# A change to a kernel

A Trainium2 kernel in raw Bass. Each change is traced through the code before it is run; then its result is given, and at the end why.

## The inputs

From the reference program:

~~~python
D_MODEL = 1024
BATCH = 1
SEQ = 512
DEPTH = 2
GRID_W = 64
CHUNK = 128
EPS = 1e-6
MIX_WIDTH = D_MODEL
RET_HEADS = 8
RET_DH = (MIX_WIDTH // 2) // RET_HEADS
RET_WIDTH = RET_HEADS * RET_DH
ROPE_BASE = 10000.0
NA_HEADS = 8
NA_DH = (MIX_WIDTH // 2) // NA_HEADS
NA_WIDTH = NA_HEADS * NA_DH
NA_WIN_R = 8
NA_WIN_C = 16
NA_QBLK = 16
AB_IN_DIM = 4 * RET_WIDTH + 3 * NA_WIDTH
SSD_INNER = 2 * D_MODEL
SSD_HEADDIM = 64
SSD_HEADS = SSD_INNER // SSD_HEADDIM
SSD_GROUPS = 4
SSD_HPG = SSD_HEADS // SSD_GROUPS
SSD_STATE = 128
SSD_CONV = 5
SSD_XBC = SSD_INNER + 2 * SSD_GROUPS * SSD_STATE
SSD_IN_DIM = SSD_INNER + SSD_XBC + 2 * SSD_HEADS
FFN_DIM = 2816
FFN_CONV = 3
N_EVEN = (DEPTH + 1) // 2
N_ODD = DEPTH // 2
CHUNK_2 = 64
N_MIXERS = 4
N_A = len(range(0, DEPTH, N_MIXERS))
N_B = len(range(1, DEPTH, N_MIXERS))
N_C = len(range(2, DEPTH, N_MIXERS))
N_D = len(range(3, DEPTH, N_MIXERS))
Q_BLOCK = 128
MLA_HEADS = 16
MLA_NOPE = 64
MLA_ROPE = 32
MLA_V = 64
def setup_inputs(seed=0):
    out = dict(first_inputs(seed))
    for name, value in second_inputs(seed + 1).items():
        if name != "x":
            out[name + "_2"] = value
    return out
def setup_inputs(seed=0):
    import zlib
    import numpy as np
    out = dict(_drawn_inputs(seed))
    spreads = {}
    factors = {'c_conv_b': 2.952,
     'norm_mix_2': 6.07,
     'norm_ffn_2': 3.682,
     'mla_q_norm_2': 8.0,
     'mla_kv_norm_2': 8.0,
     'mla_q_gain_2': 8.0,
     'mla_k_gain_2': 8.0,
     'mlstm_head_norm_2': 8.0}
    for name, (base, spread) in spreads.items():
        noise = np.random.default_rng([zlib.crc32(name.encode()), seed]).standard_normal(out[name].shape)
        drawn = base * np.exp(spread * noise) if base else spread * noise
        out[name] = __import__('jax').numpy.asarray(drawn.astype(out[name].dtype))
    for name, factor in factors.items():
        out[name] = (out[name] * factor).astype(out[name].dtype)
    return out
~~~

## The kernel

This version passes the check below. Parts that the changes do not touch are left out, as marked.

~~~python
import math
from contextlib import ExitStack
import numpy as np
import concourse.bass as bass
from concourse import mybir
F32 = mybir.dt.float32
F32R = mybir.dt.float32r
ALU = mybir.AluOpType
ACT = mybir.ActivationFunctionType
AX = mybir.AxisListType
P = 128
SEQ = 512
DM = 1024
KT = DM // P
# ... lines 15 to 62 left out
TABLE_WORDS = {k: sum(n for _, n in v) for k, v in TABLES.items()}
RPB_READ = 48 * 15
def shape_tables():
# ... lines 66 to 68 left out
    def rotation(half, width, first):
        m = np.zeros((P, width), f)
        for c in range(width):
            if c % (2 * half) < half:
                m[first + c + half, c] = -1.0
            else:
                m[first + c - half, c] = 1.0
# ... lines 76 to 103 left out
    return {k: np.concatenate([t[n].astype(f) for n, _ in v], 1) for k, v in TABLES.items()}
# ... lines 105 to 116 left out
def tiles(eng, lo, hi, group=4):
    trips = (hi - lo) // group
    if trips >= 2:
        with eng.Fori(0, trips) as r:
# ... lines 121 to 125 left out
def build(nc, A, stop=None):
    with ExitStack() as ctx:
        sems = {}
        def sem(name):
            if name not in sems:
                sems[name] = ctx.enter_context(nc.semaphore(name))
            return sems[name]
# ... lines 133 to 157 left out
        over_hn, _ = place("over_hn", 2 * KT * SEQ, at=hn_at)
# ... lines 159 to 165 left out
        bank = [ctx.enter_context(nc.psum_tensor(f"bank{i}", [P, SEQ], F32)) for i in range(8)]
# ... lines 167 to 201 left out
        def ordered(name):
            steps = [0]
            def step(eng, instruction):
                steps[0] += 1
                instruction.then_inc(sem(name), 1)
                eng.wait_ge(sem(name), steps[0])
# ... lines 208 to 256 left out
        def act_split(act, i):
# ... lines 258 to 261 left out
            act.activation(whi[:, slot * BLOCK:(slot + 1) * BLOCK], wraw[:, slot * BLOCK:(slot + 1) * BLOCK],
                           ACT.Copy).then_inc(sem("w_hi"), 1)
        def act_split_quarter(act, i, q):
            at = i % 4 * BLOCK + q * 2 * P
            act.wait_ge(sem(f"w_loaded{i % 4}"), i // 4 * 16 + 16)
            ins = act.activation(whi[:, at:at + 2 * P], wraw[:, at:at + 2 * P], ACT.Copy)
# ... lines 268 to 282 left out
        def dve_split_half(dve, i, part):
            at = i.base % 4 * BLOCK + part * (BLOCK // 2)
# ... lines 285 to 287 left out
            if part:
# ... lines 289 to 311 left out
        POSTED = (1, 2, 3, 4)
# ... lines 313 to 316 left out
        def act_norm(act, n):
            g, g0 = NORM_G[n]
            for m in range(KT):
# ... lines 320 to 324 left out
                else:
                    if n in POSTED and m == 0:
                        act.wait_ge(sem("post_unit"), 10 * n - 8)
                        act.activation(hn_parts(0)[0][:, 0:HALF], xt(0)[:, 0:HALF], ACT.Copy, scale=col(g, g0))
                    act.wait_ge(sem("x_ready"), 8 * (n - 1) + m + 1)
                if n in POSTED and m == 0:
                    act.activation(hn_parts(0)[0][:, HALF:SEQ], xt(0)[:, HALF:SEQ], ACT.Copy, scale=col(g, g0))\
# ... lines 332 to 334 left out
                act.activation(hn_parts(m)[0], xt(m), ACT.Copy, scale=col(g, g0 + m)).then_inc(sem("norm_hi"), 1)
# ... lines 336 to 412 left out
        def pe_up(pe, name, norm, segments, between=None):
            b0 = FIRST[name]
            first = 3 if norm in POSTED else 2
            pe_up_first(pe, b0, norm, (0, 0, 1) if norm in POSTED else (0, 3) if norm else (0, 2))
            if between:
                for m in range(first):
                    between(pe, m)
            for lo, hi, read, more in segments:
                for m in tiles(pe, max(lo, first), hi):
# ... lines 422 to 425 left out
                    for k in range(KT):
                        mm = three(pe, bank[m.base % 4][:, :], w_parts(i, k * P), hn_parts(k), k == 0, k == KT - 1)
                        if m.r is None and m.base == first and k == (1 if norm in POSTED else 3):
# ... lines 429 to 464 left out
        def wait_up(eng, name, m):
            eng.wait_ge(sem("w_used"), m.value(1, FIRST[name] + 1 + extra(FIRST[name])))
        def act_high(act, name, k):
# ... lines 468 to 472 left out
            act.activation(ahi[:, c:c + SEQ], src(k), ACT.Copy).then_inc(sem("a_hi"), 1)
# ... lines 474 to 499 left out
        def pe_down(pe, name, K, d, free):
            b0 = FIRST[name]
            order = BANKS_FREED.get(name, (4, 5, 6, 7, 0, 1, 2, 3))
            def part(k, m):
# ... lines 504 to 507 left out
            for lo, hi in ((2, last),) if name in FIRST_ROWS else ((0, 1), (1, last)):
                for k in tiles(pe, lo, hi):
                    pe.wait_ge(sem("a_lo"), k.value(1, A0[name] + 1))
                    pe.wait_ge(sem("w_lo"), k.value(1, b0 + 1 + extra(b0)))
                    for m in order if lo == 0 else range(KT):
                        if lo == 0:
                            free(pe, m)
                        mm = part(k, m)
                    mm.then_inc(sem("w_used"), 1)
            skew = K - 1 - last
            for s in range(KT + 2 * skew):
# ... lines 519 to 522 left out
                if skew and s < KT:
                    mm = part(At(K - 2), s)
                    if s == KT - 1:
                        mm.then_inc(sem("w_used"), 1)
                if s >= 2 * skew:
                    m = s - 2 * skew
                    part(At(K - 1), m).then_inc(sem("down_done" if m < KT - 1 else "w_used"), 1)
# ... lines 530 to 552 left out
        def wait_down(eng, name, K, d, m):
            if m < KT - 1:
                eng.wait_ge(sem("down_done"), 7 * d + m + 1)
            else:
                eng.wait_ge(sem("w_used"), FIRST[name] + K + extra(FIRST[name]))
# ... lines 558 to 561 left out
        def post_sq(m):
            return over_hn[:, m * SEQ:(m + 1) * SEQ]
# ... lines 564 to 639 left out
        for name_, (_, k_) in D_OF.items():
# ... lines 641 to 696 left out
        def before(*steps):
            return [(q, n) for q, n in steps if 0 <= n < PAIRS]
        USED = pair_counts([s for c in range(PAIRS + 1) for s in before(
            ("a11", c), ("s1", c), ("s3", c - 1), ("s4", c - 1), ("a12", c), *((("s2", c), ("a22", c - 1)) if c == PAIRS - 1 else
                                                                           (("a22", c - 1), ("s2", c))))])
        SPLIT = pair_counts([(q, 0) for q in ("a11", "s1", "a22", "a12")]
                            + [s for c in range(PAIRS) for s in [("s2", c)] + before(
# ... lines 704 to 717 left out
        SUMS = pair_counts([
            ("t3", None), ("t2", None), ("t4", None), ("low t3", None), ("low t1", None), ("s1", 0), ("s2", 0), ("s3", 0),
            ("s4", 0), ("low t2", None), ("s1", 1), ("s2", 1), ("w", 0), ("s3", 1), ("s4", 1), ("low t4", None)]
            + [s for c in range(1, PAIRS + 1) for s in ([("w", c - 1)] if c > 1 else []) + before(
                ("s1", c + 1), ("s2", c + 1)) + [("c", c - 1)] + before(("s3", c + 1), ("s4", c + 1))])
# ... lines 723 to 741 left out
        def wait_block(eng, f, n, second):
            i = first_pair(f) + 2 * n + second
            eng.wait_ge(sem(f"w_loaded{i % 4}"), i // 4 * 16 + 16)
# ... lines 745 to 779 left out
        def act_mlp_up(act, f):
# ... lines 781 to 785 left out
            def token_high(t):
# ... lines 787 to 790 left out
                act.activation(tok_hi[:, token(t)], mT[:, token(t)], ACT.Copy).then_inc(sem("sum_copied"), 1)
            def high(q, n):
# ... lines 793 to 802 left out
                act.activation(quarter_hi(f, q, n), src, ACT.Copy).then_inc(sem("w_hi"), 1)
            def copy_z(n):
# ... lines 805 to 809 left out
                act.activation(pair_bank(n, "z"), pair_bank(n, "x"), ACT.Copy).then_inc(sem("sum_copied"), 1)
# ... lines 811 to 822 left out
            def copy_w(n):
# ... lines 824 to 826 left out
                act.activation(w_copy(n), pair_bank(n, "w"), ACT.Copy).then_inc(sem("sum_copied"), 1)
            for m in range(PLAIN):
                if m == 0:
# ... lines 830 to 832 left out
                    for j in range(4):
                        ins = act.activation(over_a[:, j * SEQ:(j + 1) * SEQ], xt(j), ACT.Copy, scale=col(g, g0 + j))
# ... lines 835 to 1039 left out
        def dve_softplus(dve, k, y, t, stages=(0, 1, 2, 3)):
            u, w, c, r, l = t
            if 0 in stages:
                dve.scalar_tensor_tensor(out=u, in0=y, scalar=-1.0, in1=y, op0=ALU.mult, op1=ALU.min)\
                    .then_inc(sem("sp_neg"), 1)
            if 1 in stages:
                dve.wait_ge(sem("sp_exp"), k + 1)
                dve.tensor_scalar(w, u, 1.0, None, ALU.add).then_inc(sem("sp_w"), 1)
                dve.wait_ge(sem("sp_w"), 2 * k + 1)
                dve_order(dve, dve.tensor_scalar(c, w, 1.0, None, ALU.subtract))
                dve.tensor_tensor(c, u, c, ALU.subtract).then_inc(sem("sp_w"), 1)
            if 2 in stages:
                dve.wait_ge(sem("sp_w"), 2 * k + 2)
                dve.wait_ge(sem("sp_ln"), 2 * k + 2)
                dve_order(dve, dve.tensor_tensor(c, c, r, ALU.mult))
            if 3 in stages:
                dve_order(dve, dve.tensor_tensor(l, l, c, ALU.add))
                dve.scalar_tensor_tensor(out=y, in0=y, scalar=0.0, in1=l, op0=ALU.max, op1=ALU.add)\
                    .then_inc(sem("sp_done"), 1)
                dve.wait_ge(sem("sp_done"), k + 1)
        def act_softplus(act, k, t, stages=(0, 1)):
            u, w, c, r, l = t
            if 0 in stages:
                act.wait_ge(sem("sp_neg"), k + 1)
                act.activation(u, u, ACT.Exp).then_inc(sem("sp_exp"), 1)
            if 1 in stages:
                act.wait_ge(sem("sp_w"), 2 * k + 1)
                act.activation(l, w, ACT.Ln).then_inc(sem("sp_ln"), 1)
                act.wait_ge(sem("sp_ln"), 2 * k + 1)
                act.activation(r, l, ACT.Exp, scale=-1.0).then_inc(sem("sp_ln"), 1)
        def pe_scores(pe, n0, items, n, before):
            before(pe, n)
            it = items[n]
            if it["max_before"]:
                pe.wait_ge(sem("item_max"), n0 + it["max_before"])
            for e in range(2):
                pe.matmul(it["score"][e], it["q"][e], it["k"][e], start=True, stop=True)\
                    .then_inc(sem("item_scored"), 1)
        def turn_at(turn_banks, n, e, w):
            b = turn_banks(n)
            return (bank[b[0]], e * w) if 2 * w <= SEQ else (bank[b[e]], 0)
        def pe_softmax(pe, n0, items, soft, turned, turn_banks, first, before, hook, begun, part=None, turn_ahead=False):
            N = len(items)
            lo, hi = part or (0, N + 3)
            def turn(n):
                w = items[n]["w"]
                first(pe, n)
                if n >= 2:
                    pe.wait_ge(sem("item_turned"), n0 + n - 1)
                for e in range(2):
                    pe.wait_ge(sem("item_normed"), 2 * (n0 + n) + e + 1)
                    out, at = turn_at(turn_banks, n, e, w)
                    for c in range(0, w, P):
                        mm = pe.transpose(out[:, at + c:at + c + P], soft(n, e)[:, c:c + P], ident)
                mm.then_inc(sem("item_transposed"), 1)
            def values(n):
                it = items[n]
                w = it["w"]
                pe.wait_ge(sem("item_turned"), n0 + n + 1)
                it["free"](pe)
                for c in range(w // P):
                    for e in range(2):
                        a = e * w + c * P
                        mm = pe.matmul(it["out"][e], it["v"][e][c], turned(n)[:, a:a + P], start=c == 0, stop=c == w // P - 1)
                mm.then_inc(sem("item_valued"), 1)
            for n in range(lo, hi):
                if begun <= n < N:
                    pe_scores(pe, n0, items, n, before)
                ahead = turn_ahead and n < N
                if ahead and n >= 2:
                    turn(n - 2)
                hook(pe, n, "values")
                if n >= 3:
                    values(n - 3)
                hook(pe, n, "turn")
# ... lines 1115 to 1121 stand in the diff
                if 0 <= n - 2 < N:
                    m = n - 2
                    w = items[m]["w"]
                    act.wait_ge(sem("item_transposed"), n0 + m + 1)
                    if m >= 2:
                        act.wait_ge(sem("item_valued"), n0 + m - 1)
                    if 2 * w <= SEQ:
                        ins = act.activation(turned(m)[:, 0:2 * w], bank[turn_banks(m)[0]][:, 0:2 * w], ACT.Copy)
                    else:
                        for e in range(2):
                            ins = act.activation(turned(m)[:, e * w:e * w + w], bank[turn_banks(m)[e]][:, 0:w], ACT.Copy)
                    ins.then_inc(sem("item_turned"), 1)
                if n < N:
                    w = items[n]["w"]
                    act.wait_ge(sem("item_max"), n0 + n + 1)
# ... lines 1137 to 1144 stand in the diff
            lo, hi = part or (0, N + 1)
            for n in range(lo, hi):
                if n < N:
                    it = items[n]
                    w = it["w"]
                    ready(dve, n)
                    if n >= 3:
                        dve.wait_ge(sem("item_transposed"), n0 + n - 2)
                    for e in range(2):
                        dve.wait_ge(sem("item_scored"), 2 * (n0 + n) + (2 if it["shared"] else e + 1))
                        dve_order(dve, dve.tensor_tensor_reduce(out=soft(n, e)[:, 0:w], in0=it["score"][e], in1=it["bias"][e],
                                                                scale=1.0, scalar=NEG, op0=ALU.add, op1=ALU.max,
                                                                accum_out=stat(2, n, e)))
                    if it["minus"] is None:
                        dve.tensor_scalar(stat(0, n, 0, 2), stat(2, n, 0, 2), -1.0, None, ALU.mult).then_inc(sem("item_max"), 1)
                    else:
                        dve.tensor_tensor(stat(0, n, 0, 2), stat(2, n, 0, 2), it["minus"], ALU.mult).then_inc(sem("item_max"), 1)
                if n >= 1:
                    m = n - 1
                    w = items[m]["w"]
                    dve.wait_ge(sem("item_exp"), 2 * (n0 + m) + 2)
                    dve_order(dve, dve.reciprocal(stat(3, m, 0, 2), stat(1, m, 0, 2)))
                    for e in range(2):
                        dve.tensor_scalar(soft(m, e)[:, 0:w], soft(m, e)[:, 0:w], stat(3, m, e), None, ALU.mult)\
                            .then_inc(sem("item_normed"), 1)
                hook(dve, n)
        def stat(kind, n, e, count=1):
            c = 4 + kind * 4 + n % 2 * 2 + e
            return stats[:, c:c + count]
        RV, RG, NQ, NK, NV = 8, 12, 16, 20, 24
        SHIFT = [0, 64, 128, 192, 256, 320, 384]
        KEY0 = [0, 64, 192, 256]
        vs_ret = over_a
        vs_na = over_hn[:, 3072:3072 + 7 * SEQ]
        ab = {n: arena[:, a:a + w] for (n, w), a in zip(TABLES["ab"], [AB_T[n] for n, _ in TABLES["ab"]])}
        AB_FREE = NA_BIAS + NA_HEADS * RPB_READ
        def ret_table(h):
            w = WIDE - 1
            if h // 2 % 2 == 0:
                return mT[:, 2304 + h % 2 * w:2304 + (h % 2 + 1) * w]
            return over_hn[:, 3072 + 7 * SEQ:3072 + 7 * SEQ + w] if h % 2 == 0 else arena[:, AB_FREE:AB_FREE + w]
        def ret_arg(h):
            return mT[:, 2048 + h % 2 * P:2048 + (h % 2 + 1) * P]
        def ret_probs(s, e):
            a = (s % 2 * 2 + e) * SEQ
            return mT[:, a:a + SEQ]
        def ret_minus(h):
            return stats[:, 20 + h:21 + h]
        def na_soft(n, e):
            a = (2560, 0, 512)[n % 3] + e * 256
            return mT[:, a:a + 256]
        def na_turned(n):
            return mT[:, 3072 + n % 2 * SEQ:3072 + (n % 2 + 1) * SEQ]
        def na_turn_banks(n):
            return (2 + n % 2,)
        def na_table(h, v):
            if h < 4:
                a = h * 768 + v * 256
                return over_hn[:, a:a + 256]
            i = h % 2 * 3 + v
            a = ((0, 4, 1) if h < 6 else (5, 2, 6))[i // 2] * SEQ + i % 2 * 256
            return arena[:, a:a + 256]
        def act_ab_up(act):
            for lo, hi in ((0, 4), (4, 12), (12, 16), (16, 20), (20, 28)):
                for m in tiles(act, lo, hi):
                    if m.base == 0:
                        act_first_split(act, "ab_in", 0)
                    else:
                        act_next(act, "ab_in", m)
                    if lo == 0 and m.base == 3:
                        act_softplus(act, 0, [over_a[:, i * 16:(i + 1) * 16] for i in range(5)])
                    if lo == 12:
                        act.wait_ge(sem("ab_read"), m.value(1, 1))
                        act.activation(tile(m), tile(m), ACT.Silu).then_inc(sem("ret_gate"), 1)
# ... lines 1219 to 1258 left out
        def act_turn_values(act, lo, hi):
            for i in range(lo, hi):
                act.wait_ge(sem("v_banked"), i + 1)
                dst = vs_ret[:, i * SEQ:(i + 1) * SEQ] if i < 4 else vs_na[:, (i - 4) * SEQ:(i - 3) * SEQ]
                act.activation(dst, bank[6 + i % 2][:, :], ACT.Copy).then_inc(sem("v_turned"), 1)
# ... lines 1264 to 1366 left out
        def act_retention(act):
            for j in range(4):
# ... lines 1369 to 1376 left out
                act.activation(tile(RV + j), bank[2 + j % 2][:, :], ACT.Copy).then_inc(sem("ret_out"), 1)
# ... lines 1378 to 1398 left out
                                             op1=ALU.mult).then_inc(sem("gn_done"), 1)
        def gn_act(act, n):
            for j, s in gn_steps(n):
                if s == 0:
                    act.wait_ge(sem("gn_mean"), j + 1)
                    act.activation(tile(RV + j), bank[4][:, :], ACT.Copy).then_inc(sem("gn_centered"), 1)
                if s == 4:
                    act.wait_ge(sem("gn_var"), j + 1)
                    if j:
                        act.wait_ge(sem("gn_done"), j)
                    act_rsqrt(act, bank[5][:, :], rstd[:, :], 1.0, EPS, "gn_rstd")
        def na_free(n):
            j, b = divmod(n, 4)
            def free(pe):
                if n == 0:
                    pe.wait_ge(sem("v_turned"), 11)
                    pe.wait_ge(sem("ret_probs"), 30)
                if b == 0 and j >= 2:
                    pe.wait_ge(sem("na_out"), j - 1)
            return free
        def na_item(n):
            j, b = divmod(n, 4)
            chunks = [SHIFT.index(KEY0[b]), SHIFT.index(KEY0[b] + P)]
            return {"w": 256, "score": [bank[e][:, 0:256] for e in range(2)], "shared": False, "max_before": n,
                    "q": [tile(NQ + j, *rows(e))[:, b * P:(b + 1) * P] for e in range(2)],
                    "k": [tile(NK + j, *rows(e))[:, KEY0[b]:KEY0[b] + 256] for e in range(2)],
                    "bias": [na_table(2 * j + e, (0, 1, 1, 2)[b]) for e in range(2)], "scale": [1.0] * 2, "minus": None,
                    "v": [[vs_na[:, i * SEQ + (2 * j + e) * HD:i * SEQ + (2 * j + e + 1) * HD] for i in chunks] for e in range(2)],
                    "out": [bank[6 + j % 2][rows(e)[0]:rows(e)[1], b * P:(b + 1) * P] for e in range(2)], "free": na_free(n)}
        NA_ITEMS = [na_item(n) for n in range(16)]
        def na_before(pe, n):
            if n == 0:
                pe.wait_ge(sem("ret_probs"), 26)
        def na_first(pe, n):
            if n < 2:
                pe.wait_ge(sem("ret_out"), 3 + n)
        def na_collect(act, n):
            if n % 4 == 3:
                j = n // 4
                act.wait_ge(sem("item_valued"), n + 1)
                act.activation(tile(NV + j).rearrange("p (r c) -> p c r", r=ROWS),
                               bank[6 + j % 2][:, :].rearrange("p (c r) -> p c r", r=ROWS), ACT.Copy)\
                    .then_inc(sem("na_out"), 1)
        def pool_na_tables(pool):
            pool.wait_ge(sem("tables_loaded"), 16)
            pool.wait_ge(sem("side_loaded"), 16)
            pool.wait_ge(sem("w_used"), FIRST["ab_in"] + 28)
            def squares(j):
                pool.wait_ge(sem("gn_centered"), j + 1)
                if j:
                    pool.wait_ge(sem("gn_var"), j)
                y = tile(RV + j)
                pool.tensor_tensor(sq[:, 0:SEQ], y, y, ALU.mult).then_inc(sem("gn_sq"), 1)
            for h in range(8):
                if h in (4, 6):
                    pool.wait_ge(sem("ret_scored"), 8 * (h // 2))
                for v, shift in enumerate((16, 8, 0)):
                    a = NA_BIAS + h * RPB_READ + shift * 15
                    pool.tensor_tensor(wide(na_table(h, v), [8, SPAN], [1, ROWS]),
                                       wide(arena[:, a:a + 1], [15, SPAN], [1, ROWS]),
                                       wide(ab["namask"][:, v * 256:v * 256 + 1], [8, SPAN], [1, ROWS]), ALU.add)\
                        .then_inc(sem("na_table"), 1)
            for j in range(4):
                squares(j)
        def pe_ab_up(pe):
            def between(pe, m):
                if 16 <= m < 20:
                    pe_turn_value(pe, m - 16)
            pe_up(pe, "ab_in", 0, [(2, 4, None, 0), (4, 16, "ab_read", -3)] + [(m, m + 1, "ab_read", -3) for m in range(16, 28)],
                  between)
        def pe_na(pe, part):
            def hook(pe, n, place):
                if place != "end":
                    return
                gn_pe(pe, n)
# ... lines 1474 to 1480 stand in the diff
                if n in (8, 11, 14, 18):
# ... lines 1482 to 1488 stand in the diff
                if n == 1:
                    dve.wait_ge(sem("ret_valued"), 15)
            def hook(dve, n):
                gn_dve(dve, n)
                if n in (11, 14):
                    dve_low_part(dve, "ab_out", At(n // 3 - 3))
            dve_softmax(dve, 0, NA_ITEMS, na_soft, ready, hook, part)
        def pe_ab(pe):
            pe_retention(pe)
            pe_na(pe, (2, 19))
        def act_ab(act):
            act_retention(act)
            act_na(act, (2, 19))
        def dve_ab(dve):
            dve_retention(dve)
            dve_na(dve, (2, 17))
        def ab_ready(eng, k):
            if k.base < 4:
                eng.wait_ge(sem("gn_done"), k.base + 1)
            else:
                eng.wait_ge(sem("na_out"), k.base - 3)
        def ab_src(k):
            return tile(RV + k.base) if k.base < 4 else tile(NV + k.base - 4)
        def ab_free(pe, m):
            if m == 4:
                pe.wait_ge(sem("gn_centered"), 4)
            if m == 5:
                pe.wait_ge(sem("gn_rstd"), 4)
            if m == 0:
                pe.wait_ge(sem("item_max"), 16)
            if m == 2:
                pe.wait_ge(sem("item_turned"), 16)
            if m >= 6:
                pe.wait_ge(sem("na_out"), m - 3)
        XC, BM, CM = 16, 32, 36
        SSD_FREE = SSD_T["stepF"]
        step_f = arena[:, SSD_T["stepF"]:SSD_T["stepF"] + WIDE]
        step_b = arena[:, SSD_T["stepB"]:SSD_T["stepB"] + WIDE]
        la_s = arena[:, SSD_FREE + 2048:SSD_FREE + 2304]
        bias_s = arena[:, SSD_FREE + 3072:SSD_FREE + 3328]
        behind_s = arena[:, SSD_FREE + 3328:SSD_FREE + 3328 + P]
        ssd_dt, ssd_la, ssd_cs = (tile(i, 0, 64) for i in range(3))
        ssd_tmp = [tile(3 + i, 0, 64) for i in range(5)]
        def ssd_decay(q):
            a = (4 + q % 4 * 2) * SEQ
            return arena[:, a:a + 1024]
        def ssd_row(h, d=0, n=1):
            a = d * SEQ
            if h % 6 < 2:
                return over_a[:, (h % 6) * 1024 + a:(h % 6) * 1024 + a + n * SEQ]
            a += 14 * SEQ if h % 6 == 5 else SSD_FREE + (h % 6 - 2) * 1024
            return arena[:, a:a + n * SEQ]
        def ssd_raised(h, n=1):
            if h < 2:
                return arena[:, (14 + h) * SEQ:(14 + h + n) * SEQ]
            return mT[:, (h % 4) * SEQ:(h % 4 + n) * SEQ]
        def ssd_back(h):
            if h < 2:
                return tile(10 + h)
            return mT[:, (4 + h % 2) * SEQ:(5 + h % 2) * SEQ]
        def ssd_bias(h, t, d):
            a = t * 64 + d * 32 + h
            return bias_s[:, a:a + 1]
        def ssd_x(t):
            return tile(t)
        def ssd_z(j):
            return tile((12, BM, CM, 13)[j % 4])
        def ssd_th(j):
            return mt(6 + j % 2)
        def ssd_rs(j):
            return tile(j.quarter() + (BM + 1))
        def ssd_squares(j):
            return sq[:, SEQ:2 * SEQ] if j % 4 == 1 else sq[:, 0:SEQ]
        Z0 = FIRST["c_in"] + 25
        Z_STEPS = [q for q in range(60) if q % 2 == 0 and q not in (28, 44)]
# ... lines 1564 to 1573 left out
        def c_tiles(eng, lo, hi):
            return map(At, range(lo, hi)) if lo == 1 else tiles(eng, lo, hi)
        def act_c_up(act):
# ... lines 1577 to 1580 left out
            for lo, hi in C_SPANS:
                for m in c_tiles(act, lo, hi):
# ... lines 1583 to 1595 left out
                    if lo == 9 and m.base == 12:
                        act.wait_ge(sem("gates_turned"), 3)
                        act.activation(bias_s, bank[7][:, 0:256], ACT.Copy).then_inc(sem("gates_small"), 1)
# ... lines 1599 to 1659 left out
        def act_dt(act, m):
# ... lines 1661 to 1668 left out
            if m == 7:
                act.wait_ge(sem("gates_turned"), 1)
                act.activation(la_s, bank[5][:, 0:256], ACT.Copy).then_inc(sem("gates_small"), 1)
            if m == 9:
                act.wait_ge(sem("gates_turned"), 2)
                act.activation(ssd_cs[0:32, :], bank[6][0:32, :], ACT.Copy).then_inc(sem("cs_row"), 1)
                act.activation(ssd_cs[32:64, :], bank[6][32:64, :], ACT.Copy, scale=-1.0).then_inc(sem("cs_row"), 1)
# ... lines 1676 to 1695 left out
        def ssd_load(eng, h):
# ... lines 1697 to 1699 left out
            eng.dma_start(dst, src).then_inc(sem(f"decay_loaded{h % 6}"), 16)
# ... lines 1701 to 1809 left out
        def act_copy_x(act, g, i):
# ... lines 1811 to 1813 left out
            act.activation(ssd_x(3 - i), bank[4][:, :], ACT.Copy).then_inc(sem("ssd_x"), 1)
# ... lines 1815 to 1899 left out
        def ssd_ready(eng, k):
            eng.wait_ge(sem("ssd_out"), k.value(1, 1))
# ... lines 1902 to 1915 left out
        def mla_soft(n, e):
            a = (32 + n % 3 * 2 + e) * SEQ
            return arena[:, a:a + SEQ]
        def mla_turned(n):
            a = MLA_T["mmask"] + TABLE_WORDS["mla"] + n % 2 * 1024
            return arena[:, a:a + 1024]
        def mla_turn_banks(n):
# ... lines 1923 to 1931 left out
        def hn_tile(i):
            return over_hn[:, i * SEQ:(i + 1) * SEQ]
# ... lines 1934 to 1939 left out
        q_scale, q_minus = (over_hn[:, 15 * SEQ + i * 64:15 * SEQ + (i + 1) * 64] for i in range(2))
# ... lines 1941 to 1980 left out
        def act_latent_high(act, i):
            a, b, _, n = RMS[i]
            for m in range(a, b):
                act.wait_ge(sem("mla_hn"), m + 1)
                act.activation(latent_parts(m)[0], tile(32 + m), ACT.Copy).then_inc(sem("mla_hi"), 1)
# ... lines 1986 to 2016 left out
        def dve_rotate(dve, x, turned, done):
            dve.tensor_tensor(mla_sin(), turned[:, :], mla["msin"], ALU.mult).then_inc(sem(done), 1)
# ... lines 2019 to 2033 left out
        def wait_proj(eng, i):
            if LAST[i]:
                eng.wait_ge(sem("w_used"), PROJ[i][0] + 1)
            else:
                eng.wait_ge(sem("proj_done"), i + 1 - sum(LAST[:i]))
# ... lines 2039 to 2126 left out
        def act_mla_proj(act):
# ... lines 2128 to 2131 left out
            def read(i):
# ... lines 2133 to 2135 left out
                if kind == "rope":
                    act.activation(q_rope(j), src[:, :], ACT.Copy, scale=col("qgr")).then_inc(sem("rope_read"), 1)
# ... lines 2138 to 2141 left out
                elif kind == "q":
                    for e in range(2):
                        act.activation(tile(2 * j + e, 0, R0), src[e * R0:(e + 1) * R0, :], ACT.Copy,
# ... lines 2145 to 2148 left out
                else:
                    if j >= 2:
                        act.wait_ge(sem("mv_banked"), j - 1)
                    act.activation(mla_v(j), src[:, :], ACT.Copy).then_inc(sem("proj_read"), 1)
            def turned_value(j):
                act.wait_ge(sem("mv_banked"), j + 1)
                act.activation(vs_mla[:, 0:NT * DM].rearrange("p (t c) -> p t c", t=NT)[:, :, j * P:(j + 1) * P],
                               bank[5][:, :].rearrange("p (t c) -> p t c", t=NT), ACT.Copy).then_inc(sem("mv_turned"), 1)
# ... lines 2157 to 2161 left out
            for i in range(len(UNITS) + 2):
# ... lines 2163 to 2170 left out
                if i == 13:
# ... lines 2172 to 2174 left out
                    act.activation(q_minus, q_scale, ACT.Copy, scale=-1.0).then_inc(sem("q_scaled"), 1)
# ... lines 2176 to 2184 left out
                if s < 8:
                    pool.wait_ge(sem("rope_read"), s // 2 * 3 + 2 + s % 2)
                else:
                    pool.wait_ge(sem("krope"), 1)
                other = rope_squares(s // 2, s % 2) if s < 8 else krope_sq()
                pool.tensor_tensor(pair_squares(s), pair_squares(s), other, ALU.add).then_inc(sem("pair_sq"), 1)
        def dve_key(dve, j, heads=(0, 1)):
            dve.wait_ge(sem("head_rsqrt"), j + 1)
            src = bank[UNIT_BANK[12 + 2 * j]]
            for e in heads:
                k, lo, by = tile(16 + 2 * j + e, 0, R1), e * HD, mla_rq(j)
                dve.scalar_tensor_tensor(out=k[0:R0, :], in0=src[lo:lo + HD, :], scalar=col("kgn", 0, lo, lo + HD),
                                         in1=by[lo:lo + HD, :], op0=ALU.mult, op1=ALU.mult)
                ins = dve.tensor_tensor(k[R0:R1, :], krope(lo, lo + MLA_ROPE), by[lo:lo + MLA_ROPE, :], ALU.mult)
            if 1 in heads:
                ins.then_inc(sem("head_normed"), 1)
        def dve_mla_proj(dve):
            def rope(g):
                dve.wait_ge(sem("q_turned"), g + 1 + (g > 0))
                if g == 0:
                    dve.wait_ge(sem("tables_loaded"), 48)
                elif g == 1:
                    dve.wait_ge(sem("krope"), 4)
                else:
                    dve.wait_ge(sem("q_built"), g)
                dve_rotate(dve, q_rope(g), bank[ROPE_BANK[g]], "q_sin")
                dve.wait_ge(sem("q_sin"), g + 1)
                for i, h in enumerate((0, 2, 1, 3)):
                    lo = i * MLA_ROPE
                    ins = dve.tensor_tensor(tile(4 * g + h, R0, R1), q_rope(g)[lo:lo + MLA_ROPE, :], mla_sin()[lo:lo + MLA_ROPE, :],
                                            ALU.add)
                ins.then_inc(sem("q_built"), 1)
            for i in range(len(UNITS) + 2):
                if i in MLA_SPLITS:
                    dve_split(dve, At(PROJ[i][0] + 2))
                if i == 4:
                    dve_latent_norm(dve, 1)
                if 1 <= i <= len(UNITS) and UNITS[i - 1][0] == "rope":
                    rope(UNITS[i - 1][1])
                if i == 2:
                    dve_rope_key(dve, 1)
                if i == 9:
                    dve_latent_low(dve, 1)
                if i == 12:
                    dve.wait_ge(sem("krope"), 4)
                if i in MLA_EARLY:
                    dve_mla_soft(dve, (MLA_EARLY[i], MLA_EARLY[i] + 1))
                if 2 <= i < 28 and UNITS[i - 2][0] == "k":
                    dve_key(dve, UNITS[i - 2][1])
            dve_mla_soft(dve, (3, 4))
            dve_key(dve, 7, (0,))
            dve_mla_soft(dve, (4, 5))
            dve_key(dve, 7, (1,))
        def mla_free(n):
            j, b = divmod(n, 4)
            def free(pe):
                if b == 0:
                    pe.wait_ge(sem("mv_turned"), j + 1 if j != 1 else 8)
                if n == 0:
                    pe.wait_ge(sem("head_normed"), 7)
                if b == 0 and j >= 2:
                    pe.wait_ge(sem("mla_out"), j - 1)
            return free
        def mla_block(n):
            return (n + 1 * (n > 3)) % 4
        def mla_item(n):
            j, b = n // 4, mla_block(n)
            w, heads_, m = (b + 1) * P, (2 * j, 2 * j + 1), 4 * j + b
            apart = n > 4 and b == 0
            score = [bank[3][:, e * P:e * P + w] if apart else bank[e][:, 0:w] for e in range(2)]
            return {"w": w, "score": score, "shared": apart,
                    "max_before": 0 if apart else n - 1 if n > 5 and mla_block(n - 1) == 0 else n,
                    "q": [tile(h, 0, R1)[:, b * P:(b + 1) * P] for h in heads_],
                    "k": [tile(16 + h, 0, R1)[:, 0:w] for h in heads_], "bias": [mla["mmask"][:, SEQ - w:SEQ]] * 2,
                    "scale": [q_scale[:, 2 * m + e:2 * m + e + 1] for e in range(2)], "minus": q_minus[:, 2 * m:2 * m + 2],
# ... lines 2260 to 2272 stand in the diff
                    pe.wait_ge(sem("pair_read"), 8)
                    pe.wait_ge(sem("q_built"), 4)
                if n % 4 == 0:
                    pe.wait_ge(sem("head_normed"), n // 4 + 1)
            def first(pe, n):
                if n == 0:
                    pe.wait_ge(sem("proj_read"), 8)
                if n == 1:
                    pe.wait_ge(sem("head_rsqrt"), 8)
                if n == 2:
                    pe.wait_ge(sem("head_normed"), 6)
                if n == 3:
                    pe.wait_ge(sem("head_normed"), 8)
            def hook(pe, n, place):
                rows_ = {(31, "end"): ((0, 0, 2),), (32, "turn"): ((0, 2, 3), (1, 0, 1)), (33, "values"): ((1, 1, 3),),
# ... lines 2288 to 2301 stand in the diff
                    dve_split_quarter(dve, FIRST["mla_o"] + 1, n - 12)
                if n in (29, 30):
                    dve_low_part(dve, "mla_o", At(n - 29))
            def ready(dve, n):
                if n == 0:
                    dve.wait_ge(sem("q_scaled"), 2)
            dve_softmax(dve, len(NA_ITEMS), MLA_ITEMS, mla_soft, ready, hook, part)
        def pe_mla(pe):
            pe_mla_proj(pe)
            pe_mla_soft(pe, (3, 35))
        def act_mla(act):
            act_mla_proj(act)
            act_mla_soft(act, (3, 35))
        def dve_mla(dve):
            dve_mla_proj(dve)
            dve_mla_soft(dve, (5, 33))
        def mla_ready(eng, k):
            eng.wait_ge(sem("mla_out"), k.value(1, 1))
        def mla_src(k):
            return over_hn[:, k.base * SEQ:(k.base + 1) * SEQ]
        def mla_banks(pe, m):
            n0 = len(NA_ITEMS)
            if m == 0:
                pe.wait_ge(sem("item_max"), n0 + 31)
            if m == 4:
                pe.wait_ge(sem("mla_out"), 7)
            if m == 2:
                pe.wait_ge(sem("item_turned"), n0 + 31)
            if m == 3:
                pe.wait_ge(sem("item_max"), n0 + 32)
            if m == 6:
                pe.wait_ge(sem("item_turned"), n0 + 32)
            if m == 5:
                pe.wait_ge(sem("mla_out"), 8)
        CAP = 15.001
        vs_ml = mT
        bc_ml = arena[:, 32 * SEQ:36 * SEQ]
        ml_g, ml_f, ml_c = (tile(24 + i, 0, NGATE) for i in range(3))
        ml_tmp = [tile(27 + i, 0, NGATE) for i in range(5)]
        ml_small = over_a[:, 3 * SEQ:4 * SEQ]
        g_s, f_s, c_s, w_s = (ml_small[:, i * 144:(i + 1) * 144] if i < 3 else ml_small[:, 432:448] for i in range(4))
        def ml_exp(n):
            return tile(24 + n % 2)
        def ml_clamped(n):
            return tile(31)[:, (n % 2) * P:(n % 2 + 1) * P]
        def ml_qk(n):
            return tile(26)
        def ml_probs(n):
            return tile(27 + n % 2)
        def ml_column(h):
            return tile(36 + h % 2)
        def ml_r(h):
            return tile(29 + h % 2)
        ML_O = 17
        def ml_gate_start(n):
            return {0: 0, 3: 1, 6: 2, 8: 3, 10: 4, 12: 5, 14: 6}.get(n)
        def ml_gate_end(n):
            return {2: 0, 4: 1, 7: 2, 9: 3, 11: 4, 13: 5, 15: 6}.get(n)
        def act_ml_up(act):
            act_first_split(act, "ml_in", 6)
            for m in map(At, range(1, ML_O)):
                act_next(act, "ml_in", m)
                if m.base < 9:
                    act_ml_gates(act, m.base)
                if m.base >= 11:
                    act_ml_turn(act, m.base - 11)
        def act_ml_turn(act, j):
            act.wait_ge(sem("ml_vbanked"), j + 1)
            act.activation(vs_ml[:, 0:DM * NT].rearrange("p (t c) -> p t c", t=NT)[:, :, j * P:(j + 1) * P],
                           bank[4 + j % 2][:, :].rearrange("p (t c) -> p t c", t=NT), ACT.Copy).then_inc(sem("ml_vturned"), 1)
        def pe_ml_turn(pe, j):
            pe.wait_ge(sem("ml_read"), 10 + j)
            if j >= 2:
                pe.wait_ge(sem("ml_vturned"), j - 1)
            for t in range(NT):
# ... lines 2377 to 2429 left out
        def act_ml_gates(act, m):
# ... lines 2431 to 2438 left out
            if m == 6:
                for i, dst in enumerate((g_s, f_s)):
                    act.wait_ge(sem("gates_turned"), i + 1 + 3)
                    act.activation(dst, bank[4 + i][:, 0:144], ACT.Copy).then_inc(sem("gates_small"), 1)
            if m == 7:
                act.wait_ge(sem("gates_turned"), 3 + 3)
                act.activation(ml_c, bank[6][0:NGATE, :], ACT.Copy, scale=-1.0).then_inc(sem("ml_c"), 1)
            if m == 8:
                act.wait_ge(sem("gates_turned"), 4 + 3)
                act.activation(c_s, bank[7][:, 0:144], ACT.Copy, scale=-1.0).then_inc(sem("gates_small"), 1)
# ... lines 2449 to 2657 left out
        def ml_ready(eng, k):
            eng.wait_ge(sem("ml_out"), k.value(1, 1))
# ... lines 2660 to 2672 left out
        def hidden(kind, base):
            def ready(eng, k):
                eng.wait_ge(sem(kind), k.value(1, base + 1))
# ... lines 2676 to 2738 left out
        def _(pool):
            for v, c in CONSTS.items():
# ... lines 2741 to 2847 left out
def lay_out(inp):
# ... lines 2849 to 2854 left out
    def padded(w, first, total):
        out = np.zeros((w.shape[0], total), w.dtype)
        out[:, first:first + w.shape[1]] = w
# ... lines 2858 to 2917 left out
    out.update({f"t_{k}": v for k, v in shape_tables().items()})
    return {k: np.ascontiguousarray(v) for k, v in out.items()}
def kernel(**inputs):
# ... lines 2921 to 2924 left out
    A = {n: nc.dram_tensor(f"in_{n}", v.shape, mybir.dt.from_np(v.dtype), kind="ExternalInput").ap()
         for n, v in arrays.items()}
# ... lines 2927 to 2930 left out
    r = run_bass_kernel_spmd(nc, [{f"in_{n}": v for n, v in arrays.items()}], core_ids=[0])
    return np.ascontiguousarray(r.results[0]["out_dram"].T)[None]
~~~

## The check

Each version is built for the chip and then run in the instruction-level simulator with its race detector on. The run must end, and the outputs must be finite and agree with the reference within bounds. A version can fail by a data race, a semaphore race, a deadlock, NaN or inf, wrong values, a read of memory that it has not written, or a refusal by the build. The simulator fills memory that was never written with NaN and refuses most reads of bytes that still belong to an earlier tile.

## Change 1, to the kernel above

~~~diff
--- before.py
+++ after.py
@@ -1115,7 +1115,7 @@
                 if not ahead and 0 <= n - 2 < N:
                     turn(n - 2)
                 hook(pe, n, "end")
-        def act_softmax(act, n0, items, soft, turned, turn_banks, collect, hook, part=None):
+        def act_softmax(act, n0, items, soft, turned, turn_banks, hook, part=None):
             N = len(items)
             lo, hi = part or (0, N + 3)
             for n in range(lo, hi):
@@ -1137,8 +1137,6 @@
                     for e in range(2):
                         act.activation(soft(n, e)[:, 0:w], soft(n, e)[:, 0:w], ACT.Exp, bias=stat(0, n, e),
                                        scale=items[n]["scale"][e], accum_out=stat(1, n, e)).then_inc(sem("item_exp"), 1)
-                if n >= 3:
-                    collect(act, n - 3)
                 hook(act, n)
         def dve_softmax(dve, n0, items, soft, ready, hook, part=None):
             N = len(items)
@@ -1474,7 +1472,7 @@
                 for k, lo, hi in {15: ((0, 0, 1),), 16: ((1, 0, 1), (0, 1, 2)), 17: ((1, 1, 2), (0, 2, 3), (1, 2, 3)),
                                   18: ((0, 3, 4), (1, 3, 4))}.get(n, ()):
                     pe_row(pe, "ab_out", k, lo, hi)
-            pe_softmax(pe, 0, NA_ITEMS, na_soft, na_turned, na_turn_banks, na_first, na_before, hook, 0, part)
+            pe_softmax(pe, 0, NA_ITEMS, na_soft, na_turned, na_turn_banks, na_first, na_before, hook, 0, part, turn_ahead=True)
         def act_na(act, part):
             def hook(act, n):
                 gn_act(act, n)
@@ -1482,7 +1480,7 @@
                     na_collect(act, {8: 3, 11: 7, 14: 11, 18: 15}[n])
                 if n in (10, 13):
                     act_high(act, "ab_out", At(n // 3 - 3))
-            act_softmax(act, 0, NA_ITEMS, na_soft, na_turned, na_turn_banks, nothing, hook, part)
+            act_softmax(act, 0, NA_ITEMS, na_soft, na_turned, na_turn_banks, hook, part)
         def dve_na(dve, part):
             def ready(dve, n):
                 dve.wait_ge(sem("na_table"), 6 * (n // 4) + 6)
@@ -2260,13 +2258,9 @@
                     "v": [[vs_mla[:, t * DM + h * HD:t * DM + (h + 1) * HD] for t in range(b + 1)] for h in heads_],
                     "out": [bank[4 + j % 2][rows(e)[0]:rows(e)[1], b * P:(b + 1) * P] for e in range(2)], "free": mla_free(n)}
         MLA_ITEMS = [mla_item(n) for n in range(32)]
-        def mla_collect(act, n):
-            if n % 4 == 3:
-                j = n // 4
-                act.wait_ge(sem("item_valued"), len(NA_ITEMS) + n + 1)
-                act.activation(over_hn[:, j * SEQ:(j + 1) * SEQ], bank[4 + j % 2][:, :], ACT.Copy).then_inc(sem("mla_out"), 1)
-        def nothing(eng, n=None):
-            pass
+        def mla_collect(act, j):
+            act.wait_ge(sem("item_valued"), len(NA_ITEMS) + 4 * j + 4)
+            act.activation(over_hn[:, j * SEQ:(j + 1) * SEQ], bank[4 + j % 2][:, :], ACT.Copy).then_inc(sem("mla_out"), 1)
         def pe_mla_soft(pe, part):
             def before(pe, n):
                 if n == 0:
@@ -2288,14 +2282,16 @@
                          (34, "values"): ((0, 3, 4), (1, 3, 4))}
                 for k, lo, hi in rows_.get((n, place), ()):
                     pe_row(pe, "mla_o", k, lo, hi)
-            pe_softmax(pe, len(NA_ITEMS), MLA_ITEMS, mla_soft, mla_turned, mla_turn_banks, first, before, hook, 0, part, turn_ahead=True)
+            pe_softmax(pe, len(NA_ITEMS), MLA_ITEMS, mla_soft, mla_turned, mla_turn_banks, first, before, hook, 0, part)
         def act_mla_soft(act, part):
             def hook(act, n):
+                if n % 4 == 3 and n > 4 or n == 34:
+                    mla_collect(act, 7 if n == 34 else n // 4 - 1)
                 if 8 <= n < 12:
                     act_split_quarter(act, FIRST["mla_o"] + 1, n - 8)
                 if n in (29, 30):
                     act_high(act, "mla_o", At(n - 29))
-            act_softmax(act, len(NA_ITEMS), MLA_ITEMS, mla_soft, mla_turned, mla_turn_banks, mla_collect, hook, part)
+            act_softmax(act, len(NA_ITEMS), MLA_ITEMS, mla_soft, mla_turned, mla_turn_banks, hook, part)
         def dve_mla_soft(dve, part):
             def hook(dve, n):
                 if 12 <= n < 16:
~~~

### Trace

1. The hunks in order.
 - `act_softmax` signature: parameter `collect` goes.
 - `act_softmax` body: `if n >= 3: collect(act, n - 3)` goes; `hook(act, n)` stays last in the trip.
 - `pe_na`: `pe_softmax` gets `turn_ahead=True` (banks 2, 3, 6, 7; `item_transposed`, `item_valued`).
 - `act_na`: the argument `nothing` goes.
 - `mla_collect` takes `j`; `nothing` is deleted (banks 4, 5, `over_hn`, `mla_out`).
 - `pe_mla_soft`: `turn_ahead=True` goes, so the default False holds.
 - `act_mla_soft`: its hook calls `mla_collect`, and its `act_softmax` call loses `mla_collect`.

2. Arguments. The new signature is `(act, n0, items, soft, turned, turn_banks, hook, part=None)`. The attention call gives `act, 0, NA_ITEMS, na_soft, na_turned, na_turn_banks, hook, part`, which is eight for eight. The MLA call also gives eight. No printed line uses `nothing` any more. Its default `n=None` raises the question of a one-argument use in a left-out line; those lines are not shown, so only a residual doubt remains.

3. Which collects happen? `if n % 4 == 3 and n > 4 or n == 34` fires at n = 7, 11, ..., 31 and 34. The index `n // 4 - 1` gives 0, 1, ..., 6, and 34 gives 7. That is eight collects, in order, each once. Early trips 0 to 2 and trip 3 fire nothing. `act_mla_soft(act, (3, 35))` reaches 34. The old form fired at n = 6, 10, ..., 34, so j = 0 to 6 move one trip later. The count waited is `len(NA_ITEMS) + 4 * j + 4`, equal to the old `n + 1` with n = 4j + 3.

4. Does a later collect starve PE? `mla_free` waits `mla_out` for `j - 1` at values(4j), which PE issues in trip 4j + 3. For j = 2 that is PE trip 11 needing `mla_out` 1, given in ACT trip 7. ACT trip 7 needs values(3), PE trip 6; its copy of item 5 needs turn(5), PE trip 7; its Exp needs `item_max` of item 7, whose score PE issues in trip 7. For j = 7, values(28) in PE trip 31 needs `mla_out` 6, from ACT trip 27. No cycle.

5. The tail of MLA. `mla_banks` waits `mla_out` 7 for m = 4. The array `BANKS_FREED` is left out, so the earliest possible use is (31, "end"). Collect 6 comes in ACT trip 31, which needs turn(29), values(27) and `item_max` of item 31. PE has issued turn(29) before the "end" hook of trip 31, values(27) in trip 30, and score 31 at the head of trip 31. DVE trip 31 waits `item_transposed` for item 28, done in PE trip 30. Even that earliest placement closes. `mla_out` 8 comes in ACT trip 34 after values(31), the same trip as before.

6. MLA with turn after values. Trip n is now score(n), values(n-3), turn(n-2).
 - Trip 3: values(0) waits `item_turned` for item 0. ACT copies item 0 in trip 2, after turn(0), which PE issues in trip 2. It also waits `mv_turned` 1 and `head_normed` 7. In `dve_mla_proj` key 7 alone stands after the loop, whose printed bound covers the earlier keys, and those precede `dve_mla_soft(dve, (3, 4))`. Nothing printed there needs turn(1): DVE trip 3 waits `item_transposed` for item 0 only.
 - DVE trip 4 needs turn(1), which follows in PE trip 3.
 - Trip 5: values(2), then turn(3), whose `first` waits `head_normed` 8. That comes after DVE trip 4, which needs score 4 (PE trip 4) and Exp 3 (ACT trip 3).
 - Middle trip 11: values(8) needs item 8 copied in ACT trip 10, after turn(8) in PE trip 10. Then turn(9) needs DVE trip 10's norm.
 - Trips 32, 33, 34: values 29, 30, 31 and turns 30, 31. The guard `0 <= n - 2 < N` stops at item 31.

7. Did the old order cover a hazard that now opens? values(0) used to follow turn(1), and so the wait on `head_rsqrt` 8. values(0) writes bank 4, and `mla_free(0)` has its own wait, `pe.wait_ge(sem("head_normed"), 7)`. values(4) writes bank 5, the bank of `turned_value`, and waits `mv_turned` 8. The turned buffer alternates: the copy of item m waits `item_valued` for m - 2. The bank reuse in turn(n) waits `item_turned` for n - 2. The definition of `mla_turn_banks` is left out, but these waits stay with their instructions.

8. Apart scores write bank 3 with `max_before` 0 at n = 7, 11, ..., 31. Could a moved turn collide with them? Both orders put score(n) before turn(n-2) and after turn(n-3), so relative order of scores and turns is unchanged. Only values move between them, and values write banks 4 and 5. The suspicion closes.

9. Collect versus values on PSUM. ACT trip 7 reads bank 4 while PE may run values(4) and values(5), which write bank 5. The next write of bank 4 is values(8), which waits `mla_out` 1. The same holds for bank 5 with values(12) and `mla_out` 2. The Trainium skill's page on PSUM makes two engines on one bank and quadrant an error; the semaphore on the collecting ACTIVATE itself keeps them apart. The collected `over_hn` tiles are first consumed as `mla_o` input at ACT trips 29 and 30 for k = 0, 1, long after collects 0 and 1 in trips 7 and 11.

10. Attention with `turn_ahead`. Trip n < 16 is score(n), turn(n-2), values(n-3), "end".
 - Trip 2: turn(0) with `ret_out` 3, no values; same as before.
 - Trip 3: turn(1) now precedes values(0), so values(0)'s waits `v_turned` 11 and `ret_probs` 30 no longer stand ahead of it. turn(1) writes bank 3, which `na_first` frees by `ret_out` 4. It reads `na_soft(1, e)`, guarded by `item_normed`. The ACT copy of item 1 fills `mT[:, 3584:4096]`, a region shared with `ret_table` of head 5. That head feeds j = 2, and turn(1) waits for `ret_out` 4, so its output has been collected. The probability tiles take `mT[:, 0:2048]`, clear of that copy.
 - Middle trip 11: turn(9) needs item 7 copied in ACT trip 9. values(8) needs `na_out` 1, from ACT trip 8, whose wait is values(3).
 - Trip 14: ACT trip 14 needs turn(12), PE trip 14, then collect 11 needs values(11), same PE trip. No wait of PE in trip 14 needs ACT's trip 14 before those two.

11. The boundary. Trip 15 does turn(13), values(12). Trips 16 and 17 have `ahead` False: values(13), turn(14), then values(14), turn(15); trip 18 does values(15). Each item is turned and valued once. The hook acts only when `place == "end"`, after both in either order, so `gn_pe` and `pe_row` see the same completed set. ACT and DVE need nothing between turn(n-2) and values(n-3): DVE's norm of item n-2 in trip n-1 depends on ACT trip n-2, which needs values no later than PE trip n-2.

12. Semaphore values. `item_transposed`, `item_valued` and `item_turned` still rise once per item on one engine in item order, and `mla_out` rises in j order on ACT. No wait gains a second way to be met.

13. Weighing. The riskiest access is the early turn(1) and the copy it releases, closed by `pe.wait_ge(sem("ret_out"), 3 + n)`; next the delayed collect 6, closed by step 5. No printed fault remains; a hidden use of `nothing` or an unseen bank table is the remaining doubt. The forecast is a pass.

Verdict before the run: it passes the check (chance of passing: 86 in 100).

### Result

The version passed the check. It also gave the right result on a Trainium2 chip.

## Why change 1 passed

A near version deadlocked:

~~~text
DeadlockException: Deadlock detected!
simulate(): machine quiescent with 44 timeline(s) still parked — deadlock:
  core 0 I-1056: parked on SemWait { wait: SyncWait { sync_type: semaphore, id: 150, ant_name: Some("sum_copied"), wait_mode: sem_ge_imm, wait_value: Some(1), wait_reg: None }, receive_overhead_ns: 8 }
  core 0 I-15329: parked on SemWait { wait: SyncWait { sync_type: semaphore, id: 221, ant_name: Some("mla_out"), wait_mode: sem_ge_imm, wait_value: Some(8), wait_reg: None }, receive_overhead_ns: 29 }
[cut]
~~~

From that version to this one:

~~~diff
--- before.py
+++ after.py
@@ -2287,5 +2287,5 @@
             def hook(act, n):
                 if n % 4 == 3 and n > 4 or n == 34:
-                    mla_collect(act, n // 4 - (n < 34))
+                    mla_collect(act, 7 if n == 34 else n // 4 - 1)
                 if 8 <= n < 12:
                     act_split_quarter(act, FIRST["mla_o"] + 1, n - 8)
~~~

The easiest place to break was the last collect. Trip 34 lies off the `n % 4 == 3` pattern and needs its own condition. `mla_collect(act, 7 if n == 34 else n // 4 - 1)` gives 0 to 6 at trips 7, 11, ..., 31, then 7. Collect 7 waits `item_valued` for 16 + 28 + 4 = 48, exactly the total of 16 + 32 items, so `mla_out` reaches 8.

The near version passed `n // 4 - (n < 34)`, which at 34 is 8 - 0 = 8. That waits for 16 + 32 + 4 = 52, which no increment supplies, so ACT stops there and `mla_out` stays at 7. The message shows a timeline parked on `mla_out` with `wait_value: Some(8)`, likely the wait in `mla_banks` or `mla_ready`. The `sum_copied` wait is likely a later consequence. The printed cut does not show the `item_valued` wait itself. The deciding rule comes from the code: a wait above the semaphore's total increments never ends.

The moved turns hold because each kept its own waits: `item_turned` before `values`, `ret_out` in `na_first`, and `head_normed` 7 in `mla_free`.

The trace in hindsight. The forecast was right. Step 3 decided it: eight collects, indices 0 to 7, each once; step 4 then cleared the later collects of a cycle. Step 10 rested on a left-out width: the overlap of `ret_table` with `mT[:, 3584:4096]` depends on `WIDE`, whose value is not printed, though the `ret_out` wait closes the case either way. Steps 5, 6 and 7 also leaned on `BANKS_FREED`, `UNITS` and `mla_turn_banks`, all left out. The pass settles the doubt about a hidden use of `nothing` and, for this run, the unseen bank table. Step 3 did not set 48 against the total of `item_valued`, the number that separates the near version.

To carry over. When a collect at the end of a pipelined loop moves into a hook with a special last trip, compute its index at that trip and compare the semaphore value it waits for with the total number of increments.
